# A change to a kernel

A Trainium2 kernel in Tile for eight cores. Each change is traced through the code before it is run; then its result is given, and at the end why.

## The inputs

From the reference program:

~~~python
D_MODEL = 1024
BATCH = 1
SEQ = 1024
DEPTH = 1
HEAD_DIM = 64
NSA_HEADS = 8
NSA_KV_HEADS = 2
NSA_GROUP = NSA_HEADS // NSA_KV_HEADS
CMP_BLOCK = 32
CMP_STRIDE = 16
CMP_HIDDEN = 256
SLC_BLOCK = 64
N_SELECT = 16
WINDOW = 512
NSA_Q_BLOCK = 64
N_BRANCH = 3
CONV_CHANNELS = 256
CONV_WIDTH = 31
GLA_HEADS = 4
GLA_KEY_DIM = 128
GLA_VALUE_DIM = 256
GLA_GATE_RANK = 16
GLA_TAU = 16.0
GLA_CHUNK = 64
REL_BUCKETS = 32
REL_MAX_DIST = 128
D_FF = -(-8 * D_MODEL // (3 * 256)) * 256
PLE_DIM = 256
EPS = 1e-6
NEG = -1e30
BIG = 1e30
D_MIX = NSA_HEADS * HEAD_DIM + CONV_CHANNELS + GLA_VALUE_DIM
IN_SPLITS = (
    NSA_HEADS * HEAD_DIM,
    NSA_KV_HEADS * HEAD_DIM, NSA_KV_HEADS * HEAD_DIM,
    NSA_KV_HEADS * HEAD_DIM, NSA_KV_HEADS * HEAD_DIM,
    NSA_KV_HEADS * HEAD_DIM, NSA_KV_HEADS * HEAD_DIM,
    NSA_HEADS * N_BRANCH,
    2 * CONV_CHANNELS,
    GLA_KEY_DIM, GLA_KEY_DIM, GLA_VALUE_DIM,
    GLA_GATE_RANK,
    GLA_VALUE_DIM,
)
D_IN = sum(IN_SPLITS)
~~~

The reference program's inputs, by name, type and shape, before any split over the cores:

~~~text
x: bfloat16 [1, 1024, 1024]
p: bfloat16 [1, 1, 1024, 256]
rel_bias: bfloat16 [32, 8]
mix_norm_g: bfloat16 [1, 1024]
w_in: bfloat16 [1, 1024, 2600]
w_out: bfloat16 [1, 1024, 1024]
cmp_pos_k: bfloat16 [1, 32, 64]
cmp_w1_k: bfloat16 [1, 2048, 256]
cmp_b1_k: bfloat16 [1, 256]
cmp_w2_k: bfloat16 [1, 256, 64]
cmp_pos_v: bfloat16 [1, 32, 64]
cmp_w1_v: bfloat16 [1, 2048, 256]
cmp_b1_v: bfloat16 [1, 256]
cmp_w2_v: bfloat16 [1, 256, 64]
conv_w: bfloat16 [1, 31, 256]
conv_b: bfloat16 [1, 256]
conv_ln_g: bfloat16 [1, 256]
conv_ln_b: bfloat16 [1, 256]
gla_w_alpha: bfloat16 [1, 16, 128]
gla_b_alpha: bfloat16 [1, 128]
gla_norm_g: bfloat16 [1, 256]
ffn_norm_g: bfloat16 [1, 1024]
ffn_w_gate: bfloat16 [1, 1024, 2816]
ffn_w_up: bfloat16 [1, 1024, 2816]
ffn_w_down: bfloat16 [1, 2816, 1024]
ple_norm_g: bfloat16 [1, 1024]
ple_w_gate: bfloat16 [1, 1024, 1024]
ple_w_proj: bfloat16 [1, 256, 1024]
final_norm_g: bfloat16 [1024]
~~~

## The kernel

This version passes the check below.

~~~python
import math
import numpy as np
import ml_dtypes
import concourse.bass as bass
import concourse.tile as tile
from concourse import mybir
BF = mybir.dt.bfloat16
F32 = mybir.dt.float32
ACT = mybir.ActivationFunctionType
OP = mybir.AluOpType
AX = mybir.AxisListType
ALL8 = ("core_a", "core_b", "hbm")
GROUPS = [list(range(8))]
EPS = 1e-6
NEG = -1e30
from contextlib import ExitStack
NW = 10
NL = 5
def input_shard_spec():
    return {
        "x": (None, ALL8, None),
        "p": (None, None, ALL8, None),
        "rel_bias": (None, ALL8),
        "cmp_w1_k": (None, None, ALL8),
        "cmp_w1_v": (None, None, ALL8),
        "cmp_b1_k": (None, ALL8),
        "cmp_b1_v": (None, ALL8),
    }
def _bucket(d):
    n = np.maximum(d, 0)
    nf = np.maximum(n, 1).astype(np.float32)
    large = 16 + (np.log(nf / np.float32(16)) / np.float32(math.log(8.0)) * np.float32(16)).astype(np.int32)
    return np.where(n < 16, n, np.minimum(large, 31))
def _consts():
    bf = ml_dtypes.bfloat16
    i = np.arange(128)
    ident = (i[:, None] == i[None, :]).astype(np.float32)
    j128 = (i[:, None] + i[None, :] == 127).astype(np.float32)
    j63 = (i[:, None] + i[None, :] == 62).astype(np.float32)
    wk = np.where(i[None, :] >= i[:, None], NEG, 0.0)
    wq = np.where(i[:, None] >= i[None, :], NEG, 0.0)
    same = (i[:, None] // 64) == (i[None, :] // 64)
    tri = (same & (i[:, None] <= i[None, :])).astype(np.float32)
    cb = np.concatenate([ident, j128, j63, wk, wq, tri], axis=1).astype(bf)
    lo = (same & (i[:, None] > i[None, :])).astype(np.float32)
    cf = np.concatenate([tri / 16.0, lo / 16.0], axis=1).astype(np.float32)
    d = np.arange(2048) - 1023
    b = _bucket(d)
    oh = np.zeros((33, 2048), np.float32)
    oh[b, np.arange(2048)] += 1.0
    oh[31, :] -= 1.0
    oh[:, d < 0] = 0.0
    oh[32, d < 0] = NEG
    ind = np.zeros((3, 2, 1024), np.float32)
    ind[0, 0] = 1.0
    ind[1, 1] = 1.0
    ind[2, 0, 0:63] = 1.0
    return cb, cf, oh.astype(bf), ind.astype(bf)
def kernel(tc, ins, outs):
    nc = tc.nc
    V, S, P, T, Y = nc.vector, nc.scalar, nc.gpsimd, nc.tensor, nc.sync
    cb_np, cf_np, oh_np, ind_np = _consts()
    cb_d = nc.inline_tensor(cb_np, name="c_bf")
    cf_d = nc.inline_tensor(cf_np, name="c_f32")
    oh_d = nc.inline_tensor(oh_np, name="c_oh")
    ind_d = nc.inline_tensor(ind_np, name="c_ind")
    w3 = ins["w_in"][0].rearrange("(k p) c -> p k c", p=128)
    out = outs[0]
    vtab = nc.dram_tensor("vtab", [2048], BF)
    es = ExitStack()
    es.enter_context(tc.manual_schedule())
    main = es.enter_context(tc.tile_pool(name="main", bufs=1))
    wk = es.enter_context(tc.tile_pool(name="wk", bufs=2))
    wts = es.enter_context(tc.tile_pool(name="wts", bufs=1))
    psn = [tc.tile_pool(name="psA", bufs=8, space=bass.MemoryType.PSUM)]
    psp = [psn[0].__enter__()]
    def next_psum(name, last=False):
        psn[0].__exit__(None, None, None)
        psn[0] = tc.tile_pool(name=name, bufs=8, space=bass.MemoryType.PSUM, reuse_waits="tile")
        psp[0] = es.enter_context(psn[0]) if last else psn[0].__enter__()
    at_cm = tc.tile_pool(name="attn", bufs=1)
    at_ = at_cm.__enter__()
    def bank(dt=F32, n=512, name=None, tag="bk"):
        return psp[0].tile([128, n], dt, tag=tag, bufs=2 if tag == "p2" else 1, name=name or "pst")
    def sbank(dt=F32, n=512, name=None):
        return psp[0].tile([128, n], dt, tag="b", bufs=8, name=name or "pst")
    def big(name):
        return psp[0].tile([128, 1024], F32, tag="bb", bufs=2, name=name)
    def mm(o, l, r, st, sp, skip=False):
        T.matmul(o, l, r, start=st, stop=sp, skip_group_check=skip)
    def wload(src, shape, name):
        t = wts.tile(shape, BF, tag="w", bufs=NW, name=name)
        Y.dma_start(out=t[:], in_=src)
        return t
    def colsrc(nm, c0, n):
        return ins[nm][0].rearrange("(k p) c -> p k c", p=128)[:, :, c0:c0 + n]
    zw = main.tile([128, 512], BF, name="zw")
    V.memset(zw[:], 0.0)
    def warm(n):
        pw = sbank(name="pw")
        for _ in range(n):
            mm(pw[:], zw[:, 0:128], zw[:], True, True, True)
    xown = main.tile([128, 1024], BF, name="xown")
    Y.dma_start(out=xown[:], in_=ins["x"][0])
    vecA = main.tile([128, 128], BF, name="vecA")
    V.memset(vecA[:], 0.0)
    S.dma_start(out=vecA[0:8, :], in_=ins["mix_norm_g"][0].rearrange("(a b) -> a b", b=128))
    cb = main.tile([128, 768], BF, name="cb")
    Y.dma_start(out=cb[:], in_=cb_d[:, :])
    ident, J128, J63 = cb[:, 0:128], cb[:, 128:256], cb[:, 256:384]
    WK, WQ, TRI = cb[:, 384:512], cb[:, 512:640], cb[:, 640:768]
    ident = cb[:, 0:128]
    def bcast(eng, nm, n, src):
        t = main.tile([128, n], BF, name="bc_" + nm)
        eng.dma_start(out=t[:], in_=src.to_broadcast([128, n]))
        return t
    sqk = wts.tile([64, 8, 3, 128], BF, tag="w", bufs=NW, name="sqk")
    C0 = wload(w3[:, :, 512:896], [128, 8, 384], "C0")
    C1 = wload(w3[:, :, 896:1304], [128, 8, 408], "C1")
    C2 = wload(w3[:, :, 0:512], [128, 8, 512], "C2")
    wga = main.tile([128, 8, 16], BF, name="wga")
    S.dma_start(out=wga[:], in_=w3[:, :, 2328:2344])
    vecs = main.tile([128, 128], BF, name="vecs")
    V.memset(vecs[:], 0.0)
    rel = main.tile([33, 1], BF, name="rel")
    V.memset(rel[:], 1.0)
    P.dma_start(out=rel[0:32, :], in_=ins["rel_bias"][:, :])
    oh = wk.tile([33, 2048], BF, tag="xf", bufs=3, name="oh")
    P.dma_start(out=oh[:], in_=oh_d[:, :])
    P.dma_start(out=vecs[64:126, :], in_=ins["conv_w"][0].rearrange("l (h c) -> (l h) c", h=2))
    scr = nc.dram_tensor("scr", [8, 64], BF)
    gates_n = [0]
    def gate_on(ap):
        Y.dma_start(out=scr[gates_n[0]:gates_n[0] + 1, 0:ap.shape[-1]], in_=ap)
        gates_n[0] += 1
    mhalf = main.tile([128, 8], F32, name="mhalf")
    V.memset(mhalf[:], -0.5)
    pidp = P.partition_id()
    def rstd_of(sumsq, n, scale, w=1):
        t = wk.tile([128, w], F32, tag="rs%d" % w, bufs=4, name="rs")
        V.tensor_scalar(t[:], sumsq, scale, EPS, OP.mult, OP.add)
        r = wk.tile([128, w], F32, tag="rr%d" % w, bufs=4, name="rr")
        P.tensor_tensor(r[:], t[:], mhalf[:, 0:w], OP.pow)
        return r
    KV = at_.tile([128, 2, 8, 128], BF, name="KV")
    QK = at_.tile([128, 3, 8, 128], BF, name="QK")
    Vsw = at_.tile([128, 8, 134], BF, name="Vsw")
    HR = at_.tile([64, 8, 64], BF, name="HR")
    GA = at_.tile([128, 8, 65], F32, name="GA")
    HH = at_.tile([128, 9, 2, 32], BF, name="HH")
    RN = main.tile([128, 8, 64], BF, name="RN")
    Z = at_.tile([128, 8, 128], BF, name="Z")
    Zc = at_.tile([128, 3, 128], BF, name="Zc")
    Vc = at_.tile([128, 65], BF, name="Vc")
    gvz = at_.tile([128, 2, 256], BF, name="gvz")
    qtz = at_.tile([128, 4, 128], BF, name="qtz")
    Sz = at_.tile([128, 2, 256], BF, name="Sz")
    kca = at_.tile([128, 128], BF, name="kca")
    V.memset(HH[:, 0, :, :], 0.0)
    col_cm = tc.collective(
        replica_groups=GROUPS, sems=7,
        shared_outs=[KV[:], QK[0:64], Vsw[:], HR[:], GA[:], HH[:, 1:9], RN[:]])
    col = col_cm.__enter__()
    sems = list(col.sems)
    def xch(k, o, i, acquire, **kw):
        inc = col.remote_dma_broadcast_einops(o, i, remote_sem=sems[k], **kw)
        col.wait_inc(sems[k], inc, acquire=[acquire])
    hn = wk.tile([128, 1024], BF, tag="hn", bufs=2, name="hn")
    junk = wk.tile([128, 1024], BF, tag="junk", bufs=1, name="junk")
    ss = wk.tile([128, 1], F32, tag="ss", bufs=4, name="ss")
    S.activation(junk[:], xown[:], ACT.Square, accum_out=ss[:])
    r0 = rstd_of(ss[:], 1, 1.0 / 1024)
    V.tensor_scalar(hn[:], xown[:], r0[:], None, OP.mult)
    P.dma_start(out=vecs[32:64, 0:64], in_=ins["cmp_pos_k"][0])
    P.dma_start(out=vecs[32:64, 64:128], in_=ins["cmp_pos_v"][0])
    P.dma_start(out=vecs[0:1, 0:32], in_=ins["cmp_b1_k"][0:1, :])
    P.dma_start(out=vecs[0:1, 32:64], in_=ins["cmp_b1_v"][0:1, :])
    P.dma_start(out=vecs[8:16, :], in_=ins["ffn_norm_g"][0].rearrange("(a b) -> a b", b=128))
    P.dma_start(out=vecs[16:24, :], in_=ins["ple_norm_g"][0].rearrange("(a b) -> a b", b=128))
    WB = at_.tile([128, 32, 64], BF, name="WB")
    V.memset(WB[0:64, :, 32:64], 0.0)
    V.memset(WB[64:128, :, 0:32], 0.0)
    P.dma_start(out=WB[0:64, :, 0:32], in_=ins["cmp_w1_k"][0].rearrange("(l d) h -> d l h", d=64))
    P.dma_start(out=WB[64:128, :, 32:64], in_=ins["cmp_w1_v"][0].rearrange("(l d) h -> d l h", d=64))
    def transp(h, gcols, name):
        pa_ = sbank(BF, n=1024, name="pta_" + name)
        pb_ = sbank(BF, n=1024, name="ptb_" + name)
        for k in range(8):
            o = pa_[:, k * 128:(k + 1) * 128] if k < 5 else pb_[:, (k - 5) * 128:(k - 4) * 128]
            T.transpose(o, h[:, k * 128:(k + 1) * 128], ident)
        o = wk.tile([128, 8, 128], BF, tag="hT", bufs=2, name=name)
        V.tensor_tensor(o[:, 0:5, :], pa_[:, 0:640].rearrange("p (a b) -> p a b", a=5),
                        gcols[:, 0:5].unsqueeze(2).to_broadcast([128, 5, 128]), OP.mult)
        for k in range(5, 8):
            S.activation(o[:, k, :], pb_[:, (k - 5) * 128:(k - 4) * 128], ACT.Copy, scale=gcols[:, k:k + 1])
        return o
    warm(13)
    pt = sbank(BF, name="pt_vecA")
    T.transpose(pt[:, 0:128], vecA[:], ident)
    colA = main.tile([128, 8], F32, name="colA")
    V.tensor_copy(colA[:], pt[:, 0:8])
    xT = transp(hn, colA[:], "xT")
    warm(2)
    zb = zw[64:128, :].unsqueeze(1)
    for b in range(3):
        S.activation(QK[64:128, b, :, :].rearrange("p a b -> p (a b)").rearrange("p (a b) -> p a b", a=2),
                     zb.to_broadcast([64, 2, 512]), ACT.Copy)
    V.tensor_copy(kca[:], zw[:, 0:128])
    V.memset(kca[96:97, 0:63], 1.0)
    V.tensor_copy(Zc[:].rearrange("p a b -> p (a b)"), zw[:, 0:384])
    C3 = wts.tile([128, 8, 512], BF, tag="w", bufs=NW, name="C3")
    C4 = wts.tile([128, 8, 272], BF, tag="w", bufs=NW, name="C4")
    C5 = wts.tile([128, 8, 512], BF, tag="w", bufs=NW, name="C5")
    DG = [wts.tile([128, 31, 128], BF, tag="w", bufs=NW, name="DG%d" % c) for c in range(2)]
    cols = main.tile([128, 128], F32, name="cols")
    posT = main.tile([128, 32], BF, name="posT")
    def build_dg(a, b, eng):
        for t in range(a, b):
            c = cols[:, 64 + (t % 31) * 2 + t // 31:65 + (t % 31) * 2 + t // 31]
            if eng is S:
                S.activation(DG[t // 31][:, t % 31, :], ident, ACT.Copy, scale=c)
            else:
                eng.tensor_scalar(DG[t // 31][:, t % 31, :], ident, c, None, OP.mult)
    skv = at_.tile([128, 2, 128], BF, name="skv")
    sv = at_.tile([128, 8, 134], BF, name="sv")
    def proj(o, w, c0):
        for k in range(8):
            mm(o, w[:, k, c0:c0 + o.shape[0]], xT[:, k, :], k == 0, k == 7)
    pk = [sbank(name="pkv%d" % t) for t in range(2)]
    for t in range(2):
        proj(pk[t][:, 0:128], C0, t * 128)
    V.tensor_copy(skv[0:64, 0, :], pk[0][0:64, 0:128])
    S.copy(skv[64:128, 0, :], pk[1][0:64, 0:128])
    V.tensor_copy(skv[0:64, 1, :], pk[0][64:128, 0:128])
    S.copy(skv[64:128, 1, :], pk[1][64:128, 0:128])
    xch(0, KV[:], skv[:], KV[:], repeat="R p g t -> S p g R t")
    vrow = wk.tile([1, 2048], BF, tag="xf", bufs=3, name="vrow")
    for c in range(4):
        pv = sbank(name="pv")
        mm(pv[0:1, :], rel[:], oh[:, c * 512:c * 512 + 512], True, True)
        if c % 2 == 0:
            S.copy(vrow[:, c * 512:(c + 1) * 512], pv[0:1, :])
        else:
            V.tensor_copy(vrow[:, c * 512:(c + 1) * 512], pv[0:1, :])
    S.dma_start(out=vtab[:].rearrange("(a b) -> a b", a=1), in_=vrow[:])
    HT = at_.tile([128, 256], BF, name="HT")
    HC = at_.tile([128, 1024], BF, name="HC")
    vt = vtab[:]
    V.tensor_copy(HC[:].rearrange("p (a b) -> p a b", a=2), zw[:].unsqueeze(1).to_broadcast([128, 2, 512]))
    Y.dma_start(out=HT[:], in_=bass.AP(tensor=vt.tensor, offset=896, ap=[[1, 128], [1, 256]]))
    Y.dma_start(out=HC[0:63, :], in_=bass.AP(tensor=vt.tensor, offset=0, ap=[[16, 63], [1, 1024]]))
    cf = main.tile([128, 256], F32, name="cf")
    P.dma_start(out=cf[:], in_=cf_d[:, :])
    walpha = main.tile([16, 128], BF, name="walpha")
    P.dma_start(out=walpha[:], in_=ins["gla_w_alpha"][0])
    balpha = bcast(P, "balpha", 128, ins["gla_b_alpha"][0:1, :])
    pt = sbank(BF, name="pt_vec")
    T.transpose(pt[:, 0:128], vecs[:], ident)
    V.tensor_copy(cols[:], pt[:, 0:128])
    V.tensor_copy(posT[:], cols[:, 32:64])
    V.tensor_scalar(cols[:, 64:126], cols[:, 64:126], 0.5, None, OP.mult)
    pks, pkw = sbank(name="pks"), sbank(name="pkw")
    proj(pks[:, 0:128], C0, 256)
    proj(pkw[:, 0:128], C1, 128)
    V.memset(sv[:, :, 64:65], 1.0)
    V.memset(sv[:, :, 129:130], 1.0)
    V.memset(sv[:, :, 133:134], 0.0)
    for g in range(2):
        V.tensor_copy(sqk[:, g * 4:g * 4 + 4, 1, :], pks[g * 64:g * 64 + 64, 0:128].unsqueeze(1).to_broadcast([64, 4, 128]))
        S.copy(sqk[:, g * 4:g * 4 + 4, 2, :], pkw[g * 64:g * 64 + 64, 0:128].unsqueeze(1).to_broadcast([64, 4, 128]))
    pvs, pvw = sbank(name="pvs"), sbank(name="pvw")
    for k in range(8):
        mm(pvs[:, 0:128], xT[:, k, :], C1[:, k, 0:128], k == 0, k == 7)
    for k in range(8):
        mm(pvw[:, 0:152], xT[:, k, :], C1[:, k, 256:408], k == 0, k == 7)
    pga = sbank(name="pga")
    gaT = main.tile([16, 128], BF, name="gaT")
    proj(pga[0:16, 0:128], wga, 0)
    eg = wk.tile([128, 24], F32, tag="eg", name="eg")
    S.activation(eg[:], pvw[:, 128:152], ACT.Tanh, scale=0.5)
    for g in range(2):
        V.tensor_copy(sv[:, g * 4:g * 4 + 4, 0:64], pvs[:, g * 64:g * 64 + 64].unsqueeze(1).to_broadcast([128, 4, 64]))
        S.copy(sv[:, g * 4:g * 4 + 4, 65:129], pvw[:, g * 64:g * 64 + 64].unsqueeze(1).to_broadcast([128, 4, 64]))
    V.tensor_copy(gaT[:], pga[0:16, 0:128])
    V.tensor_scalar(sv[:, :, 130:133], eg[:].rearrange("p (a b) -> p a b", a=8), 0.5, 0.5, OP.mult, OP.add)
    pla = sbank(name="pla")
    mm(pla[:, 0:128], gaT[:], walpha[:], True, True)
    xa = at_.tile([128, 128], F32, name="xa")
    ab = at_.tile([128, 128], F32, name="ab")
    la = at_.tile([128, 128], F32, name="la")
    V.tensor_tensor(xa[:], pla[:, 0:128], balpha[:], OP.add)
    V.scalar_tensor_tensor(ab[:], xa[:], -1.0, xa[:], OP.mult, OP.min)
    build_dg(0, 10, V)
    pq = [sbank(name="pq%d" % t) for t in range(2)]
    for b in range(4):
        proj(pq[b // 2][:, (b % 2) * 128:(b % 2) * 128 + 128], C2, b * 128)
    for t in range(2):
        p3 = pq[t][:, 0:256].rearrange("p (a b) -> p a b", a=2)
        for o in range(2):
            dst, src = sqk[:, 4 * t + o:4 * t + o + 3:2, 0, :], p3[o * 64:o * 64 + 64]
            if t == 0:
                V.tensor_scalar(dst, src, 0.125, None, OP.mult)
            else:
                S.activation(dst, src, ACT.Copy, scale=0.125)
    xch(1, QK[0:64], sqk[:], QK[0:64], rearrange="R p S b t -> S p b R t")
    xch(2, Vsw[:], sv[:], Vsw[:], rearrange="R p S f -> S p R f")
    S.activation(ab[:], ab[:], ACT.Exp)
    S.activation(ab[:], ab[:], ACT.Ln, bias=1.0)
    V.scalar_tensor_tensor(la[:], xa[:], 0.0, ab[:], OP.min, OP.subtract)
    V.memset(QK[64:65, 1, :, :], 1.0)
    V.memset(QK[64:66, 2, :, :], 1.0)
    V.tensor_copy(QK[64:65, 2, :, :].rearrange("p a b -> p (a b)").rearrange("p (a b) -> p a b", a=2),
                  zw[64:65, :].unsqueeze(1).to_broadcast([1, 2, 512]))
    V.tensor_copy(Z[:].rearrange("p a b -> p (a b)").rearrange("p (a b) -> p a b", a=2), zw[:].unsqueeze(1).to_broadcast([128, 2, 512]))
    V.memset(Vc[:], 0.0)
    V.memset(Vc[0:63, 64:65], 1.0)
    W2 = at_.tile([64, 8, 2, 64], BF, name="W2")
    V.memset(W2[0:32, :, 1, :], 0.0)
    V.memset(W2[32:64, :, 0, :], 0.0)
    P.dma_start(out=W2[0:32, :, 0, :], in_=ins["cmp_w2_k"][0].rearrange("(r j) d -> j r d", j=32))
    P.dma_start(out=W2[32:64, :, 1, :], in_=ins["cmp_w2_v"][0].rearrange("(r j) d -> j r d", j=32))
    gate_on(sqk[0:1, 7, 0, 0:64])
    Y.dma_start(out=C3[:], in_=w3[:, :, 1816:2328])
    Y.dma_start(out=C4[:], in_=w3[:, :, 2328:2600])
    wo = [None, None]
    def ldo(c):
        wo[c] = wload(colsrc("w_out", c * 512, 512), [128, 8, 512], "wout%d" % c)
    pown = main.tile([128, 256], BF, name="pown")
    wpp = [None]
    def ldp():
        wpp[0] = wload(ins["ple_w_proj"][0].rearrange("(k p) c -> p k c", p=128), [128, 2, 1024], "wpp")
    fg, fu, fd, wpg = [None] * 6, [None] * 6, [None] * 6, [None] * 2
    def ldg(c, ld=wload):
        n = 512 if c < 5 else 256
        fg[c] = ld(colsrc("ffn_w_gate", c * 512, n), [128, 8, n], "fg%d" % c)
    def ldu(c, ld=wload):
        n = 512 if c < 5 else 256
        fu[c] = ld(colsrc("ffn_w_up", c * 512, n), [128, 8, n], "fu%d" % c)
    def ldd(c, ld=wload):
        n = 4 if c < 5 else 2
        fd[c] = ld(ins["ffn_w_down"][0].rearrange("(k p) c -> p k c", p=128)[:, c * 4:c * 4 + n, :], [128, n, 1024], "fd%d" % c)
    pb = sbank(name="pbias")
    for l in range(32):
        mm(pb[0:64, 0:1], WB[:, l, :], posT[:, l:l + 1], l == 0, l == 31)
    hb = main.tile([64, 1], F32, name="hb")
    V.tensor_tensor(hb[:], pb[0:64, 0:1], cols[0:64, 0:1], OP.add)
    build_dg(10, 24, V)
    build_dg(31, 49, S)
    shd = at_.tile([64, 8, 64], BF, name="shd")
    V.memset(shd[:, :, 63:64], 0.0)
    KVf = KV[:].rearrange("p g a b -> p g (a b)")
    ph = sbank(name="phid")
    phv = ph[0:64, 0:126].rearrange("p (g n) -> p g n", g=2)
    for l in range(32):
        mm(phv, WB[:, l, :], KVf[:, :, l:l + 993:16], l == 0, l == 31)
    hx = wk.tile([64, 2, 63], F32, tag="hx", name="hx")
    V.tensor_scalar(hx[:], phv, hb[:], 0.5, OP.add, OP.mult)
    he = wk.tile([64, 2, 63], F32, tag="he", name="he")
    S.activation(he[:], hx[:], ACT.Tanh)
    for g in range(2):
        V.scalar_tensor_tensor(shd[:, g * 4:g * 4 + 4, 0:63], he[:, g, :].unsqueeze(1).to_broadcast([64, 4, 63]), 1.0,
                               hx[:, g, :].unsqueeze(1).to_broadcast([64, 4, 63]), OP.add, OP.mult)
    xch(3, HR[:], shd[:], HR[:], rearrange="R p S f -> S p R f")
    build_dg(24, 31, P)
    build_dg(49, 62, P)
    glag = bcast(P, "glag", 256, ins["gla_norm_g"][0:1, :])
    lng = bcast(P, "lng", 256, ins["conv_ln_g"][0:1, :])
    lnb = bcast(P, "lnb", 256, ins["conv_ln_b"][0:1, :])
    cvb = bcast(P, "cvb", 256, ins["conv_b"][0:1, :])
    P.dma_start(out=pown[:], in_=ins["p"][0, 0])
    fing = bcast(P, "fing", 1024, ins["final_norm_g"].rearrange("(a b) -> a b", a=1))
    gate_on(shd[0:1, 7, :])
    Y.dma_start(out=C5[:], in_=w3[:, :, 1304:1816])
    ldo(0)
    ldo(1)
    for t in (gvz, qtz, Sz):
        S.activation(t[:].rearrange("p a b -> p (a b)"), zw[:], ACT.Copy)
    next_psum("psB")
    G = {}
    gqk = at_.tile([128, 256], F32, name="gqk")
    gv = at_.tile([128, 256], BF, name="gv")
    gkt = at_.tile([128, 128], F32, name="gkt")
    eb = at_.tile([128, 128], F32, name="eb")
    enb = at_.tile([128, 128], F32, name="enb")
    ekd = at_.tile([128, 128], F32, name="ekd")
    kd = at_.tile([128, 128], BF, name="kd")
    qt = at_.tile([128, 128], BF, name="qt")
    kt = at_.tile([128, 128], BF, name="kt")
    sg_ = at_.tile([128, 65], F32, name="sgla")
    def gla1b():
        pfm = bank(name="pfm")
        proj(pfm[:, 0:128], C3, 0)
        proj(pfm[:, 128:256], C3, 128)
        S.copy(gqk[:], pfm[:, 0:256])
    def gla1c():
        ptk = bank(name="ptk")
        for k in range(8):
            mm(ptk[:, 0:384], xT[:, k, :], C3[:, k, 128:512], k == 0, k == 7)
        S.copy(gv[:], ptk[:, 128:384])
        S.copy(gkt[:], ptk[:, 0:128])
        P.tensor_copy(gvz[0:64, 0, :], gv[0:64, :])
        P.tensor_copy(gvz[64:128, 1, :], gv[64:128, :])
    def gla1d():
        pcu = bank(name="pcu")
        mm(pcu[:, 0:128], la[:], cf[:, 0:128], True, True)
        mm(pcu[:, 128:256], cf[:, 128:256], la[:], True, True)
        S.activation(ekd[:], pcu[:, 128:256], ACT.Exp)
        S.activation(eb[:], pcu[:, 0:128], ACT.Exp)
        S.activation(enb[:], pcu[:, 0:128], ACT.Exp, scale=-1.0)
        P.tensor_tensor(kd[:], gkt[:], ekd[:], OP.mult)
    U01 = at_.tile([128, 2, 64], F32, name="U01")
    U0 = U01[:, 0, :]
    def gla1e():
        pU = bank(name="pU")
        mm(pU[:], kd[:], gvz[:].rearrange("p a b -> p (a b)"), True, True)
        for h in range(4):
            r = slice(h * 32, h * 32 + 32)
            S.copy(U01[r, :, :], pU[:].rearrange("p (c f) -> p c f", c=2)[r, :, h * 64:h * 64 + 64])
        P.tensor_scalar(sg_[:, 0:64], U0, eb[:, 127:128], None, OP.mult)
        P.tensor_tensor(sg_[:, 0:64], sg_[:, 0:64], U01[:, 1, :], OP.add)
        P.tensor_tensor(sg_[:, 64:65], eb[:, 63:64], eb[:, 127:128], OP.mult)
        xch(4, GA[:], sg_[:], GA[:], repeat="R p f -> S p R f")
        P.tensor_scalar(qt[:], gqk[:, 0:128], 32.0 ** -0.5, None, OP.mult)
        P.tensor_tensor(qt[:], qt[:], eb[:], OP.mult)
        P.tensor_tensor(kt[:], gqk[:, 128:256], enb[:], OP.mult)
        for h in range(4):
            P.tensor_copy(qtz[h * 32:h * 32 + 32, h, :], qt[h * 32:h * 32 + 32, :])
    grg = main.tile([128, 256], F32, name="grg")
    def gla_gate():
        pgr = bank(name="pgr")
        for k in range(8):
            mm(pgr[:, 0:256], xT[:, k, :], C4[:, k, 16:272], k == 0, k == 7)
        e = wk.tile([128, 256], F32, tag="ge", name="ge")
        S.activation(e[:], pgr[:, 0:256], ACT.Tanh, scale=0.5)
        V.scalar_tensor_tensor(e[:], e[:], 1.0, pgr[:, 0:256], OP.add, OP.mult)
        P.tensor_scalar(e[:], e[:], 0.5, None, OP.mult)
        P.tensor_tensor(grg[:], e[:], glag[:], OP.mult)
    ysm = main.tile([128, 512], BF, name="ysm")
    ycv, ygl = ysm[:, 0:256], ysm[:, 256:512]
    Sx = at_.tile([128, 8, 64], F32, name="Sx")
    def gla_scan():
        P.memset(Sx[:, 0, :], 0.0)
        for n in range(7):
            P.tensor_scalar(Sx[:, n + 1, :], Sx[:, n, :], GA[:, n, 64:65], None, OP.mult)
            P.tensor_tensor(Sx[:, n + 1, :], Sx[:, n + 1, :], GA[:, n, 0:64], OP.add)
        S0 = at_.tile([128, 2, 64], F32, name="S0")
        P.tensor_copy(S0[:, 0, :], Sx[:, bass.ds(pidp, 1), :].rearrange("p o f -> p (o f)"))
        P.tensor_scalar(S0[:, 1, :], S0[:, 0, :], eb[:, 63:64], None, OP.mult)
        P.tensor_tensor(S0[:, 1, :], S0[:, 1, :], U0, OP.add)
        for h in range(4):
            r = slice(h * 32, h * 32 + 32)
            P.tensor_copy(Sz[r, :, h * 64:h * 64 + 64], S0[r, :, :])
    aT = at_.tile([128, 4, 128], BF, name="aT")
    def gla2a():
        pa = bank(name="pa")
        mm(pa[:], kt[:], qtz[:].rearrange("p a b -> p (a b)"), True, True)
        V.tensor_tensor(aT[:], pa[:].rearrange("p (a b) -> p a b", a=4), TRI.unsqueeze(1).to_broadcast([128, 4, 128]), OP.mult)
    def gla2b():
        po = bank(name="pogla")
        for c in range(2):
            mm(po[c * 64:c * 64 + 64, 0:256], qt[:, c * 64:c * 64 + 64], Sz[:, c, :], True, False, True)
        for h in range(4):
            mm(po[:, h * 64:h * 64 + 64], aT[:, h, :], gv[:, h * 64:h * 64 + 64], False, h == 3, True)
        o2 = wk.tile([128, 256], F32, tag="o2", bufs=1, name="o2")
        S.copy(o2[:], po[:, 0:256])
        osq = wk.tile([128, 256], F32, tag="osq", bufs=1, name="osq")
        P.tensor_tensor(osq[:], o2[:], o2[:], OP.mult)
        P.tensor_tensor(o2[:], o2[:], grg[:], OP.mult)
        G["o"] = (o2, osq)
    def gla2c():
        o2, osq = G["o"]
        oss = main.tile([128, 4], F32, name="oss")
        V.tensor_reduce(oss[:], osq[:].rearrange("p (a b) -> p a b", a=4), AX.X, OP.add)
        orr = rstd_of(oss[:], 4, 1.0 / 64, w=4)
        P.tensor_tensor(ygl.rearrange("p (a b) -> p a b", a=4), o2[:].rearrange("p (a b) -> p a b", a=4),
                        orr[:].unsqueeze(2).to_broadcast([128, 4, 64]), OP.mult)
    hT = main.tile([128, 2, 160], BF, name="hTc")
    def conv1():
        pc = bank(name="pconv")
        for b in range(4):
            proj(pc[:, b * 128:(b + 1) * 128], C5, b * 128)
        e = wk.tile([128, 256], F32, tag="ge", name="ce")
        S.activation(e[:], pc[:, 256:512], ACT.Tanh, scale=0.5)
        V.scalar_tensor_tensor(hT[:, :, 32:160], e[:].rearrange("p (a b) -> p a b", a=2), 1.0,
                               pc[:, 0:256].rearrange("p (a b) -> p a b", a=2), OP.add, OP.mult)
        xch(5, HH[:, 1:9], hT[:, :, 128:160], HH[:, 1:9], repeat="R p h t -> S p R h t")
        gate_on(hT[0:1, 1, 128:160])
        ldp()
        ldg(0)
        ldu(0)
        ldd(0)
        ldg(1)
        ldu(1)
    def halo():
        P.tensor_copy(hT[:, :, 0:32], HH[:, bass.ds(pidp, 1), :, :].rearrange("p o h t -> p (o h) t"))
    def conv2(h2):
        if h2 == 0:
            G["pcv"] = bank(name="pcv")
        pcv = G["pcv"]
        for l in range(31):
            mm(pcv[:, h2 * 128:(h2 + 1) * 128], hT[:, h2, 2 + l:130 + l], DG[h2][:, l, :], l == 0, l == 30)
        if h2 == 0:
            return
        ldd(1)
        ldg(2)
        cy = main.tile([128, 256], F32, name="cy")
        V.tensor_tensor(cy[:], pcv[:, 0:256], cvb[:], OP.add)
        bst = main.tile([128, 6], F32, name="bst")
        V.bn_stats(bst[:], cy[:])
        mv = main.tile([128, 2], F32, name="mv")
        V.bn_aggr(mv[:], bst[:])
        cr = rstd_of(mv[:, 1:2], 1, 1.0)
        G["cv"] = (cy, mv, cr)
    def conv3():
        cy, mv, cr = G["cv"]
        P.tensor_scalar(cy[:], cy[:], mv[:, 0:1], cr[:], OP.subtract, OP.mult)
        P.tensor_tensor(cy[:], cy[:], lng[:], OP.mult)
        P.tensor_tensor(cy[:], cy[:], lnb[:], OP.add)
        P.tensor_scalar(cy[:], cy[:], 0.5, None, OP.mult)
    def conv4():
        cy, mv, cr = G["cv"]
        e2 = wk.tile([128, 256], F32, tag="ge", name="ge2")
        S.activation(e2[:], cy[:], ACT.Tanh)
        P.tensor_scalar(e2[:], e2[:], 1.0, None, OP.add)
        P.tensor_tensor(ycv, e2[:], cy[:], OP.mult)
    gate = Vsw[:, :, 130:133]
    sn = main.tile([128, 8, 64], BF, name="sn")
    Q = [QK[:, b, :, :].rearrange("p a b -> p (a b)") for b in range(3)]
    qa, KA = Q[0], (None, Q[1], Q[2])
    def cmp_kv():
        pk = bank(name="pkc")
        for r in range(8):
            mm(pk[0:64, 0:63], W2[:, r, 0, :], HR[:, r, 0:63], r == 0, r == 7)
        for r in range(8):
            mm(pk[0:63, 64:128], HR[:, r, 0:63], W2[:, r, 1, :], r == 0, r == 7)
        V.tensor_copy(kca[0:64, 0:63], pk[0:64, 0:63])
        S.copy(Vc[0:63, 0:64], pk[0:63, 64:128])
    def cmp_max():
        pc = bank(name="pc1")
        for i in range(8):
            o = pc[:, i * 64:i * 64 + 63]
            mm(o, qa[:, i * 128:(i + 1) * 128], kca[:, 0:63], True, False, True)
            mm(o, HC[:, i * 128:(i + 1) * 128], J63[:, 0:63], False, True, True)
        pcv_ = pc[:].rearrange("p (a b) -> p a b", a=8)
        V.tensor_reduce(Zc[:, :, 96:97], pcv_[:, 5:8, 0:63], AX.X, OP.max, negate=True)
        V.tensor_reduce(Z[:, 0:5, 96:97], pcv_[:, 0:5, 0:63], AX.X, OP.max, negate=True)
        V.tensor_scalar(Z[:, 0, 96:97], Z[:, 0, 96:97], 1e20, None, OP.min)
    def cmp_row():
        pz = bank(name="pzc")
        for a in range(3):
            mm(pz[:, a * 128:a * 128 + 128], Zc[:, a, :], ident, True, True, True)
        V.tensor_copy(qa[96:97, 640:1024], pz[96:97, 0:384])
    def pass1(i, br):
        qi = qa[:, i * 128:(i + 1) * 128]
        ka = KA[br]
        j0 = 0 if br == 1 else max(0, i - 4)
        n = (i + 1 - j0) * 128
        pq = big("pq")
        for b0 in range(0, n, 512):
            b1 = min(n, b0 + 512)
            adds = []
            for j in range(j0, i + 1):
                o = (j - j0) * 128
                if b0 <= o < b1:
                    if j == i:
                        adds.append((o, HT[:, 0:128], J128))
                    elif j == i - 1:
                        adds.append((o, HT[:, 128:256], J128))
                    elif br == 2 and j == i - 4:
                        adds.append((o, ident, WQ))
            mm(pq[:, b0:b1], qi, ka[:, j0 * 128 + b0:j0 * 128 + b1], True, not adds, True)
            for t, (o, l, r) in enumerate(adds):
                mm(pq[:, o:o + 128], l, r, False, t == len(adds) - 1, True)
        V.tensor_reduce(Z[:, i, 63 + br:64 + br], pq[:, 0:n], AX.X, OP.max, negate=True)
    opair = [None]
    def maxrow(i):
        pz = bank(name="pz")
        mm(pz[:, 0:128], Z[:, i, :], ident, True, True)
        hi = 66 if i > 4 else 97
        V.tensor_copy(qa[64:hi, i * 128:(i + 1) * 128], pz[64:hi, 0:128])
    def blocks(i):
        bl = [(i, 1, j) for j in range(i + 1)] + [(i, 2, j) for j in range(max(0, i - 4), i + 1)]
        return bl + [(i, 0, 0)] if i <= 4 else bl
    def chunk(bl, ex, c):
        part = bl[c * 4:c * 4 + 4]
        pT = bank(name="pT", tag="p2")
        for t, (i, br, j) in enumerate(part):
            qi = qa[:, i * 128:(i + 1) * 128]
            o = pT[:, t * 128:(t + 1) * 128]
            add = None
            if br == 0:
                add = (J63, HC[:, i * 128:(i + 1) * 128])
                mm(o, kca[:], qi, True, False, True)
            else:
                if j == i:
                    add = (J128, HT[:, 0:128])
                elif j == i - 1:
                    add = (J128, HT[:, 128:256])
                elif br == 2 and j == i - 4:
                    add = (ident, WK)
                mm(o, KA[br][:, j * 128:(j + 1) * 128], qi, True, add is None, True)
            if add:
                mm(o, add[0], add[1], False, True, True)
        n = len(part) * 128
        S.activation(ex[:, c * 512:c * 512 + n], pT[:, 0:n], ACT.Exp)
    def pvc(bl, ex, ts):
        for t in ts:
            if t >= len(bl):
                continue
            i, br, j = bl[t]
            po = opair[0][:, (i % 2) * 195:(i % 2) * 195 + 195]
            rhs = Vc[:] if br == 0 else Vsw[:, j, (br - 1) * 65:br * 65]
            mm(po[:, br * 65:br * 65 + 65], ex[:, t * 128:(t + 1) * 128], rhs, False, br == 0, True)
    def combine(i0):
        pair = opair[0][:, 0:390].rearrange("p (a b c) -> p a b c", a=2, b=3)
        dn = wk.tile([128, 2, 3], F32, tag="dn", name="dn")
        V.tensor_scalar(dn[:], pair[:, :, :, 64:65].rearrange("p a b c -> p a (b c)"), 1e-30, None, OP.max)
        V.reciprocal(dn[:], dn[:])
        V.tensor_tensor(dn[:], dn[:], gate[:, i0:i0 + 2, :], OP.mult)
        t0 = at_.tile([128, 2, 3, 64], F32, tag="t0", bufs=2, name="t0")
        V.tensor_tensor(t0[:], pair[:, :, :, 0:64], dn[:].unsqueeze(3).to_broadcast([128, 2, 3, 64]), OP.mult)
        t1 = at_.tile([128, 2, 64], F32, tag="t1", bufs=2, name="t1")
        E = V if i0 == 0 else P
        E.tensor_tensor(t1[:], t0[:, :, 0, :], t0[:, :, 1, :], OP.add)
        E.tensor_tensor(sn[:, i0:i0 + 2, :], t1[:], t0[:, :, 2, :], OP.add)
    def ple_proj():
        ptp = sbank(BF, n=1024, name="ptp")
        for k in range(2):
            T.transpose(ptp[:, k * 128:(k + 1) * 128], pown[:, k * 128:(k + 1) * 128], ident)
        pT_ = wk.tile([128, 256], BF, tag="pT_", bufs=1, name="pT_")
        V.tensor_copy(pT_[:], ptp[:, 0:256])
        for c in range(2):
            pb2 = sbank(name="ppp")
            for k in range(2):
                mm(pb2[:], pT_[:, k * 128:(k + 1) * 128], wpp[0][:, k, c * 512:(c + 1) * 512], k == 0, k == 1)
            S.activation(pph[:, c * 512:(c + 1) * 512], pb2[:], ACT.Copy, scale=0.5)
    pph = main.tile([128, 1024], BF, name="pph")
    yT = main.tile([128, 8, 128], BF, name="yT")
    def keep(n=1):
        for _ in range(n):
            mm(opair[0][:, 0:390], zw[:, 0:128], zw[:, 0:390], False, False, True)
    fills = {
        (7, 0): [gla1b], (7, 1): [gla1c], (7, 2): [gla1d], (7, 3): [cmp_kv],
        (6, 0): [cmp_max, gla1e], (6, 1): [cmp_row], (6, 2): [conv1],
        (5, 0): [gla_gate], (5, 1): [gla2a], (5, 2): [halo],
        (4, 0): [lambda: conv2(0)], (4, 1): [lambda: conv2(1)], (4, 2): [gla_scan],
        (3, 0): [conv3], (3, 1): [gla2b],
        (2, 0): [conv4], (2, 1): [gla2c],
    }
    def p1(n):
        if 0 <= n < 16:
            pass1(7 - n // 2, 1 + n % 2)
    for n in range(4):
        p1(n)
        if n == 2:
            maxrow(7)
    maxrow(6)
    cmpl = [(7, 0, 0), (6, 0, 0), (5, 0, 0)]
    exc = at_.tile([128, 384], BF, name="exc")
    for i in range(7, -1, -1):
        bl = blocks(i)
        ex = at_.tile([128, 13 * 128], BF, tag="ex", bufs=2, name="ex")
        nch = (len(bl) + 3) // 4
        if i == 5:
            chunk(cmpl, exc, 0)
            pvc(cmpl, exc, (0, 1))
            combine(6)
        for c in range(max(nch, 2)):
            if c < nch:
                chunk(bl, ex, c)
            if c < 2:
                p1((7 - i) * 2 + 4 + c)
            for f in fills.get((i, c), []):
                f()
            if i < 5 and not (i % 2 == 1 and c == 0):
                keep()
            if c == 0 and i % 2 == 1:
                opair[0] = bank(name="po", tag="po")
                mm(opair[0][:, 0:390], ident, zw[:, 0:390], True, False, True)
            if 0 < c <= nch:
                pvc(bl, ex, range(c * 4 - 4, c * 4))
        if i > 1:
            maxrow(i - 2)
        if max(nch, 2) == nch:
            pvc(bl, ex, range(nch * 4 - 4, len(bl)))
        if i == 5:
            pvc(cmpl, exc, (2,))
        if i % 2 == 0 and i < 6:
            combine(i)
    xch(6, RN[:], sn[:], RN[:], rearrange="R p S f -> S p R f")
    col_cm.__exit__(None, None, None)
    at_cm.__exit__(None, None, None)
    late = es.enter_context(tc.tile_pool(name="late", bufs=1, reuse_waits="tile"))
    def lload(src, shape, name):
        t = late.tile(shape, BF, tag="l", bufs=NL, name=name)
        Y.dma_start(out=t[:], in_=src)
        return t
    gate_on(RN[0:1, 7, :])
    ldu(2, lload)
    ldd(2, lload)
    ldg(3, lload)
    ldu(3, lload)
    ldd(3, lload)
    ldg(4)
    ldu(4)
    ldd(4)
    ldg(5)
    ldu(5)
    ldd(5)
    for c in range(2):
        wpg[c] = wload(colsrc("ple_w_gate", c * 512, 512), [128, 8, 512], "wpg%d" % c)
    evr = [wts.tile([128, 8, 512], BF, tag="w", bufs=NW, name="evr%d" % c) for c in range(2)]
    next_psum("psC", True)
    ptz = sbank(BF, n=1024, name="ptz")
    for k in range(4):
        T.transpose(ptz[:, k * 128:(k + 1) * 128], ysm[:, k * 128:(k + 1) * 128], ident)
    V.tensor_copy(yT[:, 4:8, :], ptz[:, 0:512].rearrange("p (a b) -> p a b", a=4))
    ple_proj()
    px = [sbank(name="px%d" % c) for c in range(2)]
    for c in range(2):
        for k in range(4, 8):
            mm(px[c][:], yT[:, k, :], wo[c][:, k, :], k == 4, False)
    warm(4)
    pty = sbank(BF, n=1024, name="pty2")
    RNf = RN[:].rearrange("p a b -> p (a b)")
    for k in range(4):
        T.transpose(pty[:, k * 128:(k + 1) * 128], RNf[:, k * 128:(k + 1) * 128], ident)
    V.tensor_copy(yT[:, 0:4, :], pty[:, 0:512].rearrange("p (a b) -> p a b", a=4))
    x1 = wk.tile([128, 1024], F32, tag="xf", bufs=3, name="x1")
    junk2 = wk.tile([128, 1024], BF, tag="junk", bufs=1, name="junk2")
    def sumsq(x, c, ss):
        sl = slice(c * 512, c * 512 + 512)
        S.activation(junk2[:, sl], x[:, sl], ACT.Square, accum_out=ss[:, c:c + 1])
    def rstd2(ss):
        t = wk.tile([128, 2], F32, tag="rs2", bufs=2, name="rs2")
        V.tensor_scalar(t[:, 0:1], ss[:, 0:1], 1.0 / 1024, EPS, OP.mult, OP.add)
        V.scalar_tensor_tensor(t[:, 1:2], ss[:, 1:2], 1.0 / 1024, t[:, 0:1], OP.mult, OP.add)
        r = wk.tile([128, 1], F32, tag="rr1", bufs=4, name="rr")
        P.tensor_tensor(r[:], t[:, 1:2], mhalf[:, 0:1], OP.pow)
        return r
    ssx = main.tile([128, 6], F32, name="ssx")
    for c in range(2):
        sl = slice(c * 512, c * 512 + 512)
        for k in range(4):
            mm(px[c][:], yT[:, k, :], wo[c][:, k, :], False, k == 3)
        V.tensor_tensor(x1[:, sl], px[c][:], xown[:, sl], OP.add)
        sumsq(x1, c, ssx[:, 0:2])
    warm(8)
    r1 = rstd2(ssx[:, 0:2])
    h1 = wk.tile([128, 1024], BF, tag="hn", bufs=2, name="h1")
    V.tensor_scalar(h1[:, 0:512], x1[:, 0:512], r1[:], None, OP.mult)
    S.activation(h1[:, 512:1024], x1[:, 512:1024], ACT.Copy, scale=r1[:])
    h1T = transp(h1, cols[:, 8:16], "h1T")
    pd = [sbank(name="pd0"), sbank(name="pd1")]
    def gateup(c):
        nb = 4 if c < 5 else 2
        pgu = [sbank(name="pg"), sbank(name="pu")]
        for wt, o in ((fg[c], 0), (fu[c], 1)):
            for f in range(nb):
                for k in range(8):
                    mm(pgu[o][:, f * 128:(f + 1) * 128], wt[:, k, f * 128:(f + 1) * 128], h1T[:, k, :], k == 0, k == 7)
        sg = wk.tile([128, 512], BF, tag="sg", bufs=2, name="sg")
        S.activation(sg[:, 0:nb * 128], pgu[0][:, 0:nb * 128], ACT.Silu)
        at = wk.tile([128, 512], BF, tag="at", bufs=2, name="at")
        V.tensor_tensor(at[:, 0:nb * 128], pgu[1][:, 0:nb * 128], sg[:, 0:nb * 128], OP.mult)
        return at
    def down(c, at):
        nb = 4 if c < 5 else 2
        for f in range(nb):
            kk = c * 4 + f
            for hf in range(2):
                mm(pd[hf][:], at[:, f * 128:(f + 1) * 128], fd[c][:, f, hf * 512:(hf + 1) * 512], kk == 0, kk == 21)
    at = gateup(0)
    for c in range(1, 7):
        at2 = gateup(c) if c < 6 else None
        down(c - 1, at)
        at = at2
    col = es.enter_context(tc.collective(replica_groups=GROUPS, sems=2, shared_outs=[evr[0][:], evr[1][:]]))
    sems = list(col.sems)
    x2 = wk.tile([128, 1024], F32, tag="xf", bufs=3, name="x2")
    x2b = wk.tile([128, 1024], BF, tag="hn", bufs=2, name="x2b")
    for c in range(2):
        sl = slice(c * 512, c * 512 + 512)
        V.tensor_tensor(x2[:, sl], pd[c][:], x1[:, sl], OP.add)
        S.copy(x2b[:, sl], x2[:, sl])
    warm(6)
    x2T = transp(x2b, cols[:, 16:24], "x2T")
    for c in range(2):
        sumsq(x2, c, ssx[:, 2:4])
    r2 = rstd2(ssx[:, 2:4])
    r2h = main.tile([128, 1], F32, name="r2h")
    V.tensor_scalar(r2h[:], r2[:], 0.5, None, OP.mult)
    pgt = [sbank(name="pgt%d" % c) for c in range(2)]
    th = wk.tile([128, 1024], F32, tag="xf", bufs=3, name="th")
    x3 = wk.tile([128, 1024], F32, tag="xf", bufs=3, name="x3")
    x3g = main.tile([128, 1024], F32, name="x3g")
    for c in range(2):
        sl = slice(c * 512, c * 512 + 512)
        for k in range(8):
            mm(pgt[c][:], x2T[:, k, :], wpg[c][:, k, :], k == 0, k == 7)
        S.activation(th[:, sl], pgt[c][:], ACT.Tanh, scale=r2h[:])
        V.scalar_tensor_tensor(th[:, sl], th[:, sl], 1.0, pph[:, sl], OP.add, OP.mult)
        V.tensor_tensor(x3[:, sl], th[:, sl], x2[:, sl], OP.add)
        sumsq(x3, c, ssx[:, 4:6])
        V.tensor_tensor(x3g[:, sl], x3[:, sl], fing[:, sl], OP.mult)
    r3 = rstd2(ssx[:, 4:6])
    fin = wk.tile([128, 1024], BF, tag="hn", bufs=2, name="fin")
    ov = out[0].rearrange("(r p) f -> p r f", r=8)
    for c in range(2):
        sl = slice(c * 512, c * 512 + 512)
        if c == 0:
            V.tensor_scalar(fin[:, sl], x3g[:, sl], r3[:], None, OP.mult)
        else:
            S.activation(fin[:, sl], x3g[:, sl], ACT.Copy, scale=r3[:])
        inc = col.remote_dma_broadcast_einops(evr[c][:], fin[:, sl], remote_sem=sems[c], repeat="R p f -> S p R f")
        col.wait_inc(sems[c], inc, acquire=[evr[c][:]])
    for c in range(2):
        Y.dma_start(out=ov[:, :, c * 512:c * 512 + 512], in_=evr[c][:])
    es.close()
~~~

## The check

Each version is built for the chip and then run in the instruction-level simulator with its race detector on. The run must end, and the outputs must be finite and agree with the reference within bounds. A version can fail by a data race, a semaphore race, a deadlock, NaN or inf, wrong values, a read of memory that it has not written, or a refusal by the build. The simulator fills memory that was never written with NaN and refuses most reads of bytes that still belong to an earlier tile. Tile gives a tile its slot at its first write; tiles of one tag take their slots in the order in which the code first writes them, while other ready work may be reordered; a deadlock over slots is found when the kernel is built.

## Change 1, to the kernel above

~~~diff
--- before.py
+++ after.py
@@ -96,6 +96,8 @@
         return ins[nm][0].rearrange("(k p) c -> p k c", p=128)[:, :, c0:c0 + n]
     zw = main.tile([128, 512], BF, name="zw")
     V.memset(zw[:], 0.0)
+    ow = main.tile([128, 512], BF, name="ow")
+    V.memset(ow[:], 1.0)
     def warm(n):
         pw = sbank(name="pw")
         for _ in range(n):
@@ -201,10 +203,6 @@
     V.tensor_copy(colA[:], pt[:, 0:8])
     xT = transp(hn, colA[:], "xT")
     warm(2)
-    zb = zw[64:128, :].unsqueeze(1)
-    for b in range(3):
-        S.activation(QK[64:128, b, :, :].rearrange("p a b -> p (a b)").rearrange("p (a b) -> p a b", a=2),
-                     zb.to_broadcast([64, 2, 512]), ACT.Copy)
     V.tensor_copy(kca[:], zw[:, 0:128])
     V.memset(kca[96:97, 0:63], 1.0)
     V.tensor_copy(Zc[:].rearrange("p a b -> p (a b)"), zw[:, 0:384])
@@ -234,6 +232,7 @@
     V.tensor_copy(skv[0:64, 1, :], pk[0][64:128, 0:128])
     S.copy(skv[64:128, 1, :], pk[1][64:128, 0:128])
     xch(0, KV[:], skv[:], KV[:], repeat="R p g t -> S p g R t")
+    warm(4)
     vrow = wk.tile([1, 2048], BF, tag="xf", bufs=3, name="vrow")
     for c in range(4):
         pv = sbank(name="pv")
@@ -254,11 +253,10 @@
     walpha = main.tile([16, 128], BF, name="walpha")
     P.dma_start(out=walpha[:], in_=ins["gla_w_alpha"][0])
     balpha = bcast(P, "balpha", 128, ins["gla_b_alpha"][0:1, :])
-    pt = sbank(BF, name="pt_vec")
-    T.transpose(pt[:, 0:128], vecs[:], ident)
-    V.tensor_copy(cols[:], pt[:, 0:128])
-    V.tensor_copy(posT[:], cols[:, 32:64])
-    V.tensor_scalar(cols[:, 64:126], cols[:, 64:126], 0.5, None, OP.mult)
+    zb = zw[64:128, :].unsqueeze(1)
+    for b in range(3):
+        S.activation(QK[64:128, b, :, :].rearrange("p a b -> p (a b)").rearrange("p (a b) -> p a b", a=2),
+                     zb.to_broadcast([64, 2, 512]), ACT.Copy)
     pks, pkw = sbank(name="pks"), sbank(name="pkw")
     proj(pks[:, 0:128], C0, 256)
     proj(pkw[:, 0:128], C1, 128)
@@ -283,6 +281,11 @@
         S.copy(sv[:, g * 4:g * 4 + 4, 65:129], pvw[:, g * 64:g * 64 + 64].unsqueeze(1).to_broadcast([128, 4, 64]))
     V.tensor_copy(gaT[:], pga[0:16, 0:128])
     V.tensor_scalar(sv[:, :, 130:133], eg[:].rearrange("p (a b) -> p a b", a=8), 0.5, 0.5, OP.mult, OP.add)
+    pt = sbank(BF, name="pt_vec")
+    T.transpose(pt[:, 0:128], vecs[:], ident)
+    V.tensor_copy(cols[:], pt[:, 0:128])
+    V.tensor_copy(posT[:], cols[:, 32:64])
+    V.tensor_scalar(cols[:, 64:126], cols[:, 64:126], 0.5, None, OP.mult)
     pla = sbank(name="pla")
     mm(pla[:, 0:128], gaT[:], walpha[:], True, True)
     xa = at_.tile([128, 128], F32, name="xa")
@@ -290,7 +293,7 @@
     la = at_.tile([128, 128], F32, name="la")
     V.tensor_tensor(xa[:], pla[:, 0:128], balpha[:], OP.add)
     V.scalar_tensor_tensor(ab[:], xa[:], -1.0, xa[:], OP.mult, OP.min)
-    build_dg(0, 10, V)
+    build_dg(0, 8, V)
     pq = [sbank(name="pq%d" % t) for t in range(2)]
     for b in range(4):
         proj(pq[b // 2][:, (b % 2) * 128:(b % 2) * 128 + 128], C2, b * 128)
@@ -307,10 +310,12 @@
     S.activation(ab[:], ab[:], ACT.Exp)
     S.activation(ab[:], ab[:], ACT.Ln, bias=1.0)
     V.scalar_tensor_tensor(la[:], xa[:], 0.0, ab[:], OP.min, OP.subtract)
-    V.memset(QK[64:65, 1, :, :], 1.0)
-    V.memset(QK[64:66, 2, :, :], 1.0)
-    V.tensor_copy(QK[64:65, 2, :, :].rearrange("p a b -> p (a b)").rearrange("p (a b) -> p a b", a=2),
-                  zw[64:65, :].unsqueeze(1).to_broadcast([1, 2, 512]))
+    def fill(dst, src):
+        V.tensor_copy(dst.rearrange("p a b -> p (a b)").rearrange("p (a b) -> p a b", a=2),
+                      src.unsqueeze(1).to_broadcast([dst.shape[0], 2, 512]))
+    fill(QK[64:65, 1, :, :], ow[64:65, :])
+    fill(QK[64:66, 2, :, :], ow[64:66, :])
+    fill(QK[64:65, 2, :, :], zw[64:65, :])
     V.tensor_copy(Z[:].rearrange("p a b -> p (a b)").rearrange("p (a b) -> p a b", a=2), zw[:].unsqueeze(1).to_broadcast([128, 2, 512]))
     V.memset(Vc[:], 0.0)
     V.memset(Vc[0:63, 64:65], 1.0)
@@ -344,8 +349,6 @@
         mm(pb[0:64, 0:1], WB[:, l, :], posT[:, l:l + 1], l == 0, l == 31)
     hb = main.tile([64, 1], F32, name="hb")
     V.tensor_tensor(hb[:], pb[0:64, 0:1], cols[0:64, 0:1], OP.add)
-    build_dg(10, 24, V)
-    build_dg(31, 49, S)
     shd = at_.tile([64, 8, 64], BF, name="shd")
     V.memset(shd[:, :, 63:64], 0.0)
     KVf = KV[:].rearrange("p g a b -> p g (a b)")
@@ -361,8 +364,8 @@
         V.scalar_tensor_tensor(shd[:, g * 4:g * 4 + 4, 0:63], he[:, g, :].unsqueeze(1).to_broadcast([64, 4, 63]), 1.0,
                                hx[:, g, :].unsqueeze(1).to_broadcast([64, 4, 63]), OP.add, OP.mult)
     xch(3, HR[:], shd[:], HR[:], rearrange="R p S f -> S p R f")
-    build_dg(24, 31, P)
-    build_dg(49, 62, P)
+    build_dg(31, 46, S)
+    build_dg(16, 31, P)
     glag = bcast(P, "glag", 256, ins["gla_norm_g"][0:1, :])
     lng = bcast(P, "lng", 256, ins["conv_ln_g"][0:1, :])
     lnb = bcast(P, "lnb", 256, ins["conv_ln_b"][0:1, :])
@@ -639,13 +642,17 @@
     def keep(n=1):
         for _ in range(n):
             mm(opair[0][:, 0:390], zw[:, 0:128], zw[:, 0:390], False, False, True)
+    def keep(n=1):
+        kp = bank(name="kp")
+        for _ in range(n):
+            mm(kp[:], zw[:, 0:128], zw[:], True, True, True)
     fills = {
-        (7, 0): [gla1b], (7, 1): [gla1c], (7, 2): [gla1d], (7, 3): [cmp_kv],
-        (6, 0): [cmp_max, gla1e], (6, 1): [cmp_row], (6, 2): [conv1],
-        (5, 0): [gla_gate], (5, 1): [gla2a], (5, 2): [halo],
-        (4, 0): [lambda: conv2(0)], (4, 1): [lambda: conv2(1)], (4, 2): [gla_scan],
-        (3, 0): [conv3], (3, 1): [gla2b],
-        (2, 0): [conv4], (2, 1): [gla2c],
+        (7, 0): [gla1b, lambda: build_dg(8, 12, V)], (7, 1): [gla1c, lambda: build_dg(12, 16, V)], (7, 2): [gla1d, lambda: build_dg(46, 50, V)], (7, 3): [cmp_kv],
+        (6, 0): [cmp_max, gla1e], (6, 1): [cmp_row, conv1, lambda: build_dg(50, 54, V)], (6, 2): [lambda: build_dg(54, 62, V)],
+        (5, 0): [gla_gate], (5, 1): [gla2a], (5, 2): [halo, gla_scan],
+        (4, 0): [lambda: conv2(0)], (4, 1): [lambda: conv2(1)],
+        (3, 0): [conv3],
+        (2, 0): [conv4, gla2b], (1, 0): [gla2c],
     }
     def p1(n):
         if 0 <= n < 16:
@@ -672,13 +679,13 @@
                 p1((7 - i) * 2 + 4 + c)
             for f in fills.get((i, c), []):
                 f()
-            if i < 5 and not (i % 2 == 1 and c == 0):
-                keep()
+            keep(2)
             if c == 0 and i % 2 == 1:
                 opair[0] = bank(name="po", tag="po")
                 mm(opair[0][:, 0:390], ident, zw[:, 0:390], True, False, True)
             if 0 < c <= nch:
                 pvc(bl, ex, range(c * 4 - 4, c * 4))
+        keep(1)
         if i > 1:
             maxrow(i - 2)
         if max(nch, 2) == nch:
~~~

### Trace

1. The hunks, in order.
 - `ow` is added to `main`: [128,512] bf16, 1024 B per partition, memset to 1.0.
 - The zero fill of `QK[64:128]` moves from before C3 to after `balpha`.
 - `warm(4)` follows exchange 0: one `sbank` tile, psA tag "b".
 - The `vecs` transpose with the `cols` and `posT` writes moves behind the `sv` writes.
 - `build_dg(0, 10, V)` becomes (0, 8).
 - Three QK memset/copy lines become `fill` calls.
 - The DG work is divided anew over S, P and V, partly inside `fills`.
 - A second `keep` allocates `kp` by `bank`, psB tag "bk".
 - `conv1`, `gla_scan`, `gla2b` and `gla2c` move in `fills`.
 - `keep(2)` runs for every (i, c), and `keep(1)` after each c loop.

2. Who writes `ow` before its first read? `V.memset(ow[:], 1.0)` stands beside `zw`, and `fill(QK[64:65, 1, :, :], ow[64:65, :])` reads it much later on the same engine through a tracked tile. Both sides are SBUF bf16, 1×2×512 and 2×2×512 elements, with matching starts at partition 64. Growth is 1 KiB. Closed.

3. Can the late zero fill erase the ones? The `S.activation(QK[64:128, b...` lines are now traced after `balpha`, still before the `fill` calls, which follow exchange 2. A write after a write on overlapping bytes is tracked by Tile. The exchange lands in `QK[0:64]`, a disjoint set of partitions. In `fill`, block 2 gets ones on rows 64 and 65, then zeros on row 64, as the memsets and the copy did. Closed.

4. Does anything read `cols` or `posT` before the moved transpose? The lines now between are projections, `sv` and `sqk` copies and the `eg` Tanh; none names `cols`. `colA` serves `xT`. The first reader is `build_dg(0, 8, V)`, after the 0.5 scaling. Bias matmuls on `posT` and `hb` come later still. Closed.

5. Are all 62 diagonals built before conv2? The ranges are 0-8, 8-12, 12-16, 16-31 (P), 31-46 (S), 46-50, 50-54, 54-62. They tile 0..61 with no gap: DG0 holds t 0..30, DG1 holds 31..61. The last, at (6, 2), exists because i=6 has 7+5=12 blocks, nch=3. conv2(0) is traced at (4, 0). GpSimd and ScalarE operands are SBUF only. In the "w" tag the first writes run C0, C1, C2, sqk, DG0, C3, C4, DG1, C5, wout0, so DG1 is still written before C5. Closed.

6. Do the moved stages keep their inputs? `conv1` at (6, 1) needs C5 and xT. `halo` and then `gla_scan` run at (5, 2); i=5 has 6+5=11 blocks, nch=3, so c=2 is reached. `gla_scan` reads GA from exchange 4, issued at (6, 0). `gla2b` at (2, 0) follows `gla2a` and `gla_scan`; `gla2c` at (1, 0) follows `gla2b`, and i=1 has 5 blocks. `ysm` is read after the loop. Closed.

7. PSUM in psB: "bk" 1 bank, "p2" 2, "bb" 2 tiles of 4 KiB = 4 banks, "po" 1. The sum is 8. `kp` adds no tag, but it joins "bk", whose only slot comes from `bufs=2 if tag == "p2" else 1`. Each new "bk" tile must therefore wait until every accessor of the one before it is done. Which "bk" tiles outlive a single function call?

8. First trip: at (7, 0) `gla1b` writes `pfm` and S copies it to `gqk`; all accessors of `pfm` are traced before `keep(2)`. `kp` then waits on the copy and overwrites with its two matmuls of 512 columns. At (7, 1) `ptk` waits for the `kp` matmuls. No cycle. The same shape holds for `ptk`, `pcu`, `pk`, `pc`/`pU`, `pz`/`pconv`, `pgr` and `pa`.

9. Middle trip, i=4: blocks 5+5+1=11, nch=3. At c=0 the fill is `conv2(0)`: `G["pcv"] = bank(name="pcv")`, then 31 matmuls into columns 0..127, then `if h2 == 0: return`. The tile remains in use: `conv2(1)` at c=1 takes `pcv = G["pcv"]`, writes columns 128..255, and `V.tensor_tensor(cy[:], pcv[:, 0:256], cvb[:], OP.add)` reads all of it.

10. Between them stands the unconditional `keep(2)` of (4, 0): `kp = bank(name="kp")` and `mm(kp[:], ...)`. Its first write needs the single "bk" slot, held by `pcv`. That release depends on conv2(1)'s 31 matmuls and on the `cy` add. Those matmuls follow `kp` on the TensorE queue, and the TensorE skill page says matmuls start and complete in program order. So the `kp` matmul waits on work queued behind it.

11. Could the removed `keep` have had the same effect? The old one wrote `opair[0][:, 0:390]`, the "po" bank, and took no new tile. At i=4, c=0 and c=1 the other allocations are `pT` ("p2") and `pq` ("bb"); `maxrow` comes only after the c loop. So nothing used "bk" between the two halves before the change.

12. Could something lift conv2(1) above `kp`? The kernel enters `tc.manual_schedule()`, and the printed lines place `kp` first on TensorE. Only a scheduler passing later matmuls over a blocked one could escape, since conv2(1) itself needs no new "bk" slot. How far manual scheduling permits that is not printed; the name points to the written order. The question stays slightly open, leaning to the cycle.

13. Remaining trips: at (2, 0) `po` of `gla2b` is copied to `o2` before `kp`; at (1, 0) `gla2c` takes no bank. The last trip, i=0, has no fill, and `keep(2)`, `keep(1)` only chain `kp` tiles. `keep(1)` before `maxrow` merely precedes `pz`. None forms another cycle.

14. Forecast: data flow, DG coverage, QK fills and space all close. The fault met first should be the "bk" slot: `pcv` is held across (4, 0) to (4, 1) while `kp` asks for the same bank between, so TensorE waits on its own later matmuls. A slot cycle of this kind would be found at the build as a deadlock.

Verdict before the run: it deadlocks (chance of passing: 17 in 100).

### Result

The version deadlocked.

~~~text
concourse.bass_interp.DeadlockException: Deadlock detected!
Tile kp_1087 (needed by I-1088, InstMatmult from kernel.py::90) is waiting for a slot of tag 'bk' of pool 'psB' (bufs=1); all of that tag's slots are held by pcv_1055.
Tile fg2_1136 (needed by I-1137, InstDMACopy from kernel.py::93) is waiting for a slot of tag 'w' of pool 'wts' (bufs=10); all of that tag's slots are held by DG1_224, fd0_872, fd1_1134, fg0_868, fg1_874, fu0_870, fu1_876, wout0_548, wout1_550, wpp_866.
If the tiles on a line above must be live at the same time, raise bufs= for their tag or give some of them another tag.
Core 0, ins I-1089, InstMatmult from kernel.py::90 deadlocked waiting for instruction I-1088, InstMatmult from kernel.py::90 to start in instruction I-1089
Core 0, ins I-1091, InstMatmult from kernel.py::90 deadlocked waiting for instruction I-1089, InstMatmult from kernel.py::90 to start in instruction I-1091
Core 0, ins I-1096, InstMatmult from kernel.py::90 deadlocked waiting for instruction I-1095, InstMatmult from concourse/kernels/
~~~

## Trying a fix

Step 10 found the fault: `kp_1087` of the first `keep(2)` at (4, 0) waits for the one slot of tag `bk`, held by `pcv_1055`, whose release needs conv2(1), queued behind it. `fg2_1136` waits on `DG1_224`, another tile conv2(1) must finish with. The message is cut after I-1096.

~~~diff
--- before.py
+++ after.py
@@ -651,5 +651,5 @@
         (6, 0): [cmp_max, gla1e], (6, 1): [cmp_row, conv1, lambda: build_dg(50, 54, V)], (6, 2): [lambda: build_dg(54, 62, V)],
         (5, 0): [gla_gate], (5, 1): [gla2a], (5, 2): [halo, gla_scan],
-        (4, 0): [lambda: conv2(0)], (4, 1): [lambda: conv2(1)],
+        (4, 0): [lambda: conv2(0), lambda: conv2(1)],
         (3, 0): [conv3],
         (2, 0): [conv4, gla2b], (1, 0): [gla2c],
~~~

Both halves of `pcv` and its only reader, the `cy` add, are now traced before `keep(2)` of (4, 0), so `kp` waits only on earlier work. PSUM still fills 8 banks. After conv2(1) releases `DG1`, `fg2` can take its slot; `fd1` takes that of `DG0`. The inputs `hT` and all 62 diagonals are written by (6, 2) and (5, 2). No other tile of tag `bk` crosses a `keep`. The remaining risk is a race in the moved stages. Chance of passing: 86 in 100.

The patched version passed the check.

The pass confirms that finishing both halves of `conv2` before `keep(2)` of (4, 0) removes the slot cycle and that no second fault lay behind it; the patched version was not run on a chip. The patch cures the fault. Every `keep` call stays, but none now stands between the two halves, and the `conv2` fill of (4, 1) is gone. The moved stages passed together; none was tested alone.

## Why change 1 failed

The deciding rule is that a tag with one slot gives it to the next tile only when every accessor of the tile before is done; it comes from `bufs=2 if tag == "p2" else 1` and the message. Before the change `pcv` could stay open from (4, 0) to (4, 1), because the old `keep` wrote into `opair[0]`, tag "po", and nothing took a "bk" tile between the halves.

On a chip. The build stops while the instructions are being ordered, so no program exists and nothing reaches a chip.

The trace in hindsight. The forecast was right. Step 10 decided it, resting on steps 7 and 9, which hold. Step 12's open doubt, whether the order lifts conv2(1) above `kp`, is settled by the message: it does not. The patched version writes conv2(1) ahead of `kp` instead, and passes.

To carry over. When a change adds a tile to a tag, check whether earlier tiles of that tag that are still in use across the new allocation fill all its slots, and whether the work that would release one of them is ordered behind the new tile's first write.
